# A change to a kernel

A Trainium2 kernel in raw Bass for eight cores. Each change is traced through the code before it is run; then its result is given, and at the end why.

## The inputs

From the reference program:

~~~python
D_MODEL = 1024
BATCH = 8
SEQ = 2048
DEPTH = 4
N_MIXERS = 3
N_A_LAYERS = (DEPTH + 2) // 3
N_B_LAYERS = (DEPTH + 1) // 3
N_C_LAYERS = DEPTH // 3
A_CHUNK = 128
A_GROUPS = 8
A_WIDTH = 3 * D_MODEL
A_GROUP_DIM = A_WIDTH // A_GROUPS
B_WIDTH = D_MODEL
B_WINDOWS = (2, 4, 8, 16)
B_GROUPS = len(B_WINDOWS)
B_GROUP_DIM = B_WIDTH // B_GROUPS
C_WIDTH = D_MODEL
C_KERNEL = 31
MLP_HIDDEN = 4 * D_MODEL
EPS = 1e-6
kernel_name = "interleaved_gmlp_pool_conformer_trunk"
def setup_inputs(seed: int = 0) -> dict:
    key = jax.random.key(seed)
    ks = iter(jax.random.split(key, 32))
    def nrm(shape, scale):
        return jax.random.normal(next(ks), shape, jnp.float32) * scale
    def gain(shape, noise=0.05):
        return 1.0 + nrm(shape, noise)
    na, nb, nc = N_A_LAYERS, N_B_LAYERS, N_C_LAYERS
    return {
        "x": nrm((BATCH, SEQ, D_MODEL), 1.0),
        "norm_mix": gain((DEPTH, D_MODEL)),
        "norm_mlp": gain((DEPTH, D_MODEL)),
        "norm_final": gain((D_MODEL,)),
        "a_w_in": nrm((na, D_MODEL, 2 * A_WIDTH), D_MODEL ** -0.5),
        "a_b_in": nrm((na, 2 * A_WIDTH), 0.01),
        "a_vn_g": gain((na, A_WIDTH)),
        "a_vn_b": nrm((na, A_WIDTH), 0.01),
        "a_w_s": nrm((na, A_GROUPS, A_CHUNK, A_CHUNK), A_CHUNK ** -0.5),
        "a_b_s": gain((na, A_GROUPS, A_CHUNK), 0.1),
        "a_w_out": nrm((na, A_WIDTH, D_MODEL), A_WIDTH ** -0.5),
        "b_w_in": nrm((nb, D_MODEL, B_WIDTH), D_MODEL ** -0.5),
        "b_w_grp": nrm((nb, B_GROUPS, B_GROUP_DIM, B_GROUP_DIM), B_GROUP_DIM ** -0.5),
        "b_b_grp": nrm((nb, B_GROUPS, B_GROUP_DIM), 0.01),
        "b_scale": gain((nb, B_WIDTH), 0.1),
        "b_w_out": nrm((nb, B_WIDTH, D_MODEL), B_WIDTH ** -0.5),
        "c_w_in": nrm((nc, D_MODEL, 2 * C_WIDTH), D_MODEL ** -0.5),
        "c_w_dw": nrm((nc, C_KERNEL, C_WIDTH), C_KERNEL ** -0.5),
        "c_b_dw": nrm((nc, C_WIDTH), 0.01),
        "c_ln_g": gain((nc, C_WIDTH)),
        "c_ln_b": nrm((nc, C_WIDTH), 0.01),
        "c_w_out": nrm((nc, C_WIDTH, D_MODEL), C_WIDTH ** -0.5),
        "m_w1": nrm((DEPTH, D_MODEL, MLP_HIDDEN), D_MODEL ** -0.5),
        "m_w2": nrm((DEPTH, MLP_HIDDEN, D_MODEL), MLP_HIDDEN ** -0.5),
    }
~~~

## The kernel

This version passes the check below. Parts that the changes do not touch are left out, as marked.

~~~python
import numpy as np
from contextlib import ExitStack
import concourse.bass as bass
import concourse.mybir as mybir
from concourse.bass_utils import run_bass_kernel_spmd
F32 = mybir.dt.float32
F32R = mybir.dt.float32r
BF16 = mybir.dt.bfloat16
AF = mybir.ActivationFunctionType
ALU = mybir.AluOpType
DSIZE = {F32: 4, F32R: 4, BF16: 2}
D = 1024
KC = 8
AW = 3072
ACJ = 24
HID = 4096
EPS = 1e-6
# ... lines 18 to 46 left out
def build_pvec(inp):
    pv = np.zeros((128, NPCOL), dtype=np.float32)
    def put(name, v):
        c = _cols(v)
        pv[:, PCOLS[name]:PCOLS[name] + c.shape[1]] = c
# ... lines 52 to 60 left out
    put("b_scale", inp["b_scale"][0])
    pv[:, PCOLS["c_mask"]:PCOLS["c_mask"] + 8] = np.arange(128)[:, None] % 8 == np.arange(8)[None, :]
# ... lines 63 to 68 stand in the diff
        self.lo, self.hi = lo, hi
        self.w = set()
        self.r = set()
        self.subs = []
        self.dead = False
        if lo is not None:
            keep = []
            for o in Res.live:
                if o.lo < hi and lo < o.hi:
                    self.r |= o.used()
                    o.kill()
                    if o.lo < lo:
                        keep.append(Res._rest(o, o.lo, lo))
                    if o.hi > hi:
                        keep.append(Res._rest(o, hi, o.hi))
                else:
                    keep.append(o)
            keep.append(self)
            Res.live = keep
    def used(self):
        u = self.w | self.r
        for x in self.subs:
            u |= x.used()
        return u
    def kill(self):
        self.dead = True
        for x in self.subs:
            x.kill()
    @staticmethod
    def _rest(o, lo, hi):
        n = Res()
        n.lo, n.hi, n.r, n.dead = lo, hi, o.used(), True
        return n
    def split(self, n):
        l = []
        for _ in range(n):
            x = Res()
            x.w, x.r = set(self.w), set(self.r)
            l.append(x)
        self.subs += l
        return l
class Lazy:
    def __init__(self, bank, f):
        self.bank, self.f = bank, f
    def get(self):
        return self.f(self.bank.phys)
class Bank(Res):
    def __init__(self):
        super().__init__()
        self.refs = []
        self.phys = None
    def v(self, f=lambda t: t[:]):
        return Lazy(self, f)
def _r(a):
    return a.get() if isinstance(a, Lazy) else a
def I(_method, *args, **kwargs):
# ... lines 125 to 130 stand in the diff
class Sched:
    ENGS = ("pe", "act", "dve", "pool", "sp")
# ... lines 133 to 143 left out
    def op(self, eng, fns, rd=(), wr=(), cost=0.1, dma=None, nbytes=0, table=None, after=(), tag="", port=False):
# ... lines 145 to 147 left out
        o.i, o.eng, o.fns, o.cost, o.dma, o.nbytes, o.table, o.tag = len(self.ops), eng, fns, cost, dma, nbytes, table, tag
        o.port = port or (eng == "pool" and dma is None)
# ... lines 150 to 186 left out
        order = {e: [] for e in self.ENGS}
# ... lines 188 to 277 left out
        self.order = order
        self.total = max(o.end for o in ops)
    def emit(self, block, banks):
# ... lines 281 to 331 left out
        def play(eng):
            def body(e):
# ... lines 334 to 337 left out
                for lst, o in plan[eng]:
# ... lines 339 to 345 left out
                    o.fns[-1](e).then_inc(sems[o.pos], 1 if o.dma is None else 16)
# ... lines 347 to 359 left out
def c_pe(n, cols=512):
    return n * (cols * 0.4167 + 1.5) * 1e-3 if cols >= 256 else n * 0.06
# ... lines 362 to 375 stand in the diff
    NT = S // 512
    nc = bass.Bass("TRN2", target_bir_lowering=False)
    es = ExitStack()
    Res.live = []
    sc = Sched(nc, es)
    kinds = sorted(set(l % 3 for l in layers))
    dram = {}
    def din(name, shape):
        dram[name] = nc.dram_tensor(name, list(shape), F32, kind="ExternalInput").ap()
# ... lines 385 to 396 left out
    if 2 in kinds:
# ... lines 398 to 400 left out
        din("c_b_dw", (D,))
        din("c_w_out", (1, 2, 128, 4096))
# ... lines 403 to 409 stand in the diff
    used = {}
    def place(name, shape, dt, off, nres):
        used[name] = used.get(name, 0) + 1
# ... lines 413 to 416 left out
    def pers(name, shape, dt, nres=1):
        t, rs, size = place(name, shape, dt, cur[0], nres)
        cur[0] += (size + 31) // 32 * 32
        return t, rs
    X_OFF = cur[0]
    xT, x_r = pers("xT", (128, KC, S), F32, KC * NT)
    x_part = {}
    def xr(kc, tt, cs=slice(0, 512)):
        return x_part[(kc, tt, cs.start)] if cs.stop - cs.start < 512 else x_r[kc * NT + tt]
# ... lines 426 to 430 left out
    pv, (pv_res,) = pers("pv", (128, NPCOL), F32)
    onesr, (onesr_res,) = pers("onesr", (128, 128), F32R)
# ... lines 433 to 440 stand in the diff
        sqb.append((t, nc.alloc_sbuf_tensor_at(f"sqr{i}", [128, 512], F32R, offset=r.lo), r))
    sacc, (sacc_r,) = pers("sacc", (128, 512), F32)
    acc1, (acc1_r,) = pers("acc", (128, 512), F32R)
    rsb = [pers(f"rs{i}", (128, 512), F32) for i in range(2)]
    Z0 = cur[0]
    def zone(name, shape, dt, off, nres=1):
        return place(name, shape, dt, Z0 + off, nres)[:2]
    def xzone(name, shape, dt, off, nres=1):
# ... lines 449 to 452 left out
    last_load = [None]
    w_ops = []
    def take_slot():
        i = ring_n[0] % NSLOT
        ring_n[0] += 1
        return ring[i]
    def load_w(name, idx, blk, view, after=(), parts=1):
        a, b = view
        t, r, key = take_slot()
        n = a * b // parts
        rs = r.split(parts) if parts > 1 else [r]
        for i in range(parts):
            last_load[0] = sc.op("pool", I("dma_start", out=t[:, i * n:(i + 1) * n], in_=dram[name][idx, blk, :, i * n:(i + 1) * n],
                                           max_dma_last_dim=8192), wr=[rs[i]], cost=0.95,
                                 dma=key if i == 0 else sc.dma_key(f"{name}_{idx}_{blk}_{i}"), nbytes=512 * n, after=after[i] if parts > 1 and after else after, tag="load")
            w_ops.append(last_load[0])
        return t[:, 0:a * b].rearrange("p (a b) -> p a b", a=a), rs if parts > 1 else r
    def sp_dma(name, out, in_, rd=(), wr=(), nbytes=0, after=()):
        return sc.op("sp", I("dma_start", out=out, in_=in_), rd=rd, wr=wr, cost=0.06, dma=sc.dma_key(name),
                     nbytes=nbytes, after=after, tag=name)
    sp_dma("params", pv[:], dram["pvec"], wr=[pv_res], nbytes=128 * NPCOL * 4)
    first_x = []
    def load_x(tt, qs=range(4), after=()):
# ... lines 476 to 481 left out
        for tt in range(1, NT):
            load_x(tt)
    sc.op("dve", I("memset", onesf[:], 1.0), wr=[onesf_res])
    sc.op("dve", I("tensor_scalar", out=onesr[:], in0=onesf[:], scalar1=1.0 / D, scalar2=None, op0=ALU.mult),
          rd=[onesf_res], wr=[onesr_res])
# ... lines 487 to 509 stand in the diff
              rd=rd + [eps_res], wr=wr, cost=c_act(n), table="lnexp", tag="ln")
        sc.op("act", I("activation", out=out, in_=out, func=AF.Exp, scale=-0.5), wr=wr, cost=c_act(n), table="lnexp", tag="exp")
# ... lines 512 to 514 left out
    def warm(n, after=()):
        bk = Bank()
        sc.op("pe", [MM(bk.v(lambda t: t[:, 0:128]), sel[:], sel[:], True, True) for _ in range(n)], rd=[sel_res], wr=[bk], cost=c_pe(n, 128),
              after=after, tag="warm")
    def rms(tt, dst=None, mode="pool", cs=slice(0, 512), after=()):
# ... lines 520 to 523 left out
        bk = Bank()
# ... lines 525 to 550 left out
    def scale_x(kc, tt, gcol, out, wr, eng):
        if eng == "act":
            return sc.op("act", I("activation", out=out, in_=xs(kc, tt), func=AF.Copy, scale=pv[:, gcol + kc:gcol + kc + 1]),
                  rd=[xr(kc, tt), pv_res], wr=wr, cost=c_act(), tag="xg")
# ... lines 555 to 659 stand in the diff
            self.gcol = PCOLS[f"norm_mix{l}"]
            self.bucol, self.vgcol, self.vbcol = PCOLS[f"a_bu{ia}"], PCOLS[f"a_vng{ia}"], PCOLS[f"a_vnb{ia}"]
            self.h = [None] * NT
# ... lines 663 to 671 stand in the diff
            wmb, (wmb_r,) = self.wmb = zone("a_wmb", (128, 8, 128), BF16, SM_OFF + 12 * KB)
            ws, (ws_r,) = zone("a_ws", (128, 8, 128), F32, off)
# ... lines 674 to 680 left out
            for half in range(2):
# ... lines 682 to 684 left out
                for cj in range(half * 12, half * 12 + 12):
                    g = cj // 3
                    j = g - half * 4
# ... lines 688 to 700 stand in the diff
                xv_r = [Res(X_OFF + vp * 4 * S + 4096 + c * 1024, X_OFF + vp * 4 * S + 5120 + c * 1024) for c in range(4) for vp in range(6)]
            def vr(tt, c, vp):
# ... lines 703 to 866 left out
            for tt in range(NT):
                if not first or tt not in (pair or (0,)):
                    for vp in range(6):
# ... lines 870 to 877 stand in the diff
                USP(tt)
# ... lines 879 to 881 left out
                elif pair and tt == 1:
                    load_x(2, (3,), after=last_sp)
# ... lines 884 to 889 stand in the diff
        def __init__(self, l):
            self.gcol = PCOLS[f"norm_mix{l}"]
            self.h = [None] * NT
            self.rs = {}
# ... lines 894 to 914 stand in the diff
                sc.op("act", I("activation", out=wgs[:, k, :], in_=wg[:, k, :], func=AF.Copy, scale=pv[:, bscol + k:bscol + k + 1]),
                      rd=[wg_r, pv_res], wr=[wgs_r[k]], cost=c_act(256), tag="wgs")
# ... lines 917 to 932 left out
            for hh in range(2):
                w_, wr_ = wo[hh]
                for j in range(4):
                    dc = hh * 4 + j
                    sc.op("pe", [MM(bk.v(lambda t, dc=dc: t[:, 2 * dc:2 * dc + 2]), w_[:, ec, j * 128:(j + 1) * 128], bp[:, ec, :],
# ... lines 938 to 961 stand in the diff
                hT, hr = h[tt]
                for hh in range(2):
                    w_, wr_ = load_w("b_w_in", 0, hh, (8, 512))
# ... lines 965 to 981 left out
            def P(tt):
                for g in range(4):
# ... lines 984 to 986 left out
                    for c in range(2):
                        ini, ri = (0.0, []) if tt == 0 else (carry[:, g, c:c + 1], [ca_r[g]])
                        sc.op("dve", I("tensor_tensor_scan", out=src[:, c, :], data0=t[:, c, 16:W], data1=t[:, c, 16 - wn:W - wn],
                                       initial=ini, op0=ALU.add, op1=ALU.subtract), rd=[tr] + ri, wr=[sr[c]], cost=1.15, port=True,
                              tag="scan")
# ... lines 992 to 998 stand in the diff
                    if tt == 0:
# ... lines 1000 to 1006 left out
            def S2(tt):
                for dc in range(KC):
                    bk = Bank()
                    hh = dc // 4
                    for half in ((0, 1, 2, 3),):
                        order = [(g, kk) for g in half for kk in range(2)]
                        sc.op("pe", [MM(bk.v(), wf[:, 2 * g + kk, dc * 128:(dc + 1) * 128], pl[(tt, g)][0][:, kk, :],
                                        g == 0 and kk == 0, g == 3 and kk == 1) for g, kk in order],
                              rd=[wf_r[2 * (2 * g + kk) + hh] for g, kk in order] + [pl[(tt, g)][1][kk] for g, kk in order],
                              wr=[bk], cost=c_pe(8), tag="S2")
# ... lines 1017 to 1022 stand in the diff
                    if h[tt + 1] is None:
                        self.norm(tt + 1)
# ... lines 1025 to 1030 stand in the diff
    class MixC:
        def __init__(self, l):
            self.gcol = PCOLS[f"norm_mix{l}"]
# ... lines 1034 to 1061 stand in the diff
            E += 128 + 1920
            mv, mv_r = zone("c_mv", (128, 16, 2), F32, E, 16)
# ... lines 1064 to 1090 left out
            def proj(Q, c0, nc_, s, w, wr_, yb, yr):
                bk = Bank()
# ... lines 1093 to 1107 stand in the diff
                    inv_sqrt(rr[:], crms_bk.v(lambda t: t[:, 0:32]), [crms_bk], [rr_r], 32)
                if Q == 0 and s < CRMS[-1]:
# ... lines 1110 to 1114 left out
            early = []
# ... lines 1116 to 1172 left out
            def ur(i, q):
                u_r = ub[i][1]
# ... lines 1175 to 1182 stand in the diff
            cms = {}
            built = {}
            def build(i, j):
                Q = stages[i][0]
                built[(i, j)] = taps(*units[i][j], *cms[Q], "dve" if j % 4 == 3 or i > 2 and j % 2 else "pool")
            for i, (Q, c0, nc_) in enumerate(stages):
                if c0 == 0:
                    w, wr_ = load_w("c_w_in", 0, Q, (8, 512))
# ... lines 1191 to 1230 left out
                bn(3, q)
# ... lines 1232 to 1238 stand in the diff
            for kc in range(3, KC):
                for tt in range(NT):
# ... lines 1241 to 1305 left out
            for qg in range(4):
# ... lines 1307 to 1311 left out
                for dc in range(0 if qg else 5, KC):
                    bk = Bank()
                    cwo(qg, dc, bk, 0, KC)
# ... lines 1315 to 1322 stand in the diff
    sc.dma_key("out")
    def store(tt, cs=slice(0, 512)):
        n = cs.stop - cs.start
        rs = None
        if final:
            rs = rms(tt, None, "pe" if n == 128 else "dve" if tt == NT - 2 else "pool", cs)
        parts = n < 512
# ... lines 1330 to 1334 left out
        def end():
            k = KC // 2 if n == 128 else 2
            for k0 in range(0, KC, k):
                rr = [xr(kc, tt, cs) for kc in range(k0, k0 + k)]
                x_ = xT[:, k0:k0 + k, tt * 512 + cs.start:tt * 512 + cs.stop]
                if final and parts:
                    sc.op("dve", I("tensor_tensor", out=x_, in0=x_, in1=rs[0].unsqueeze(1).broadcast_to([128, k, n]), op=ALU.mult),
                          rd=[rs[1]], wr=rr, cost=c_dve(k * n), port=True, tag="fin")
                elif final:
                    for kc in range(k0, k0 + k):
                        sc.op("dve", I("scalar_tensor_tensor", out=xs(kc, tt), in0=xs(kc, tt), scalar=pv[:, gain_f + kc:gain_f + kc + 1],
                                       in1=rs[0], op0=ALU.mult, op1=ALU.mult), rd=[rs[1], pv_res], wr=[xr(kc, tt)],
                              cost=c_dve(n), port=True, tag="fin")
                sc.op("sp", I("dma_start", out=out_d[tt, :, k0:k0 + k, cs], in_=x_), rd=rr, cost=0.06, dma="out", nbytes=128 * 4 * k * n,
                      tag="out")
        return end
    mixers = []
# ... lines 1352 to 1361 stand in the diff
    sc.schedule()
# ... lines 1363 to 1369 left out
def tiles(w, rows, cols):
    L, K, N = w.shape
    w = w.reshape(L, K // (128 * rows), rows, 128, N // cols, cols).transpose(0, 4, 1, 3, 2, 5)
    return w.reshape(L, -1, 128, rows * cols)
def in_maps_for(inp, x_shards, layers, final):
    f = lambda k: np.asarray(inp[k], dtype=np.float32)
    kinds = set(l % 3 for l in layers)
    shared = {"pvec": build_pvec(inp)}
# ... lines 1378 to 1387 left out
    if 2 in kinds:
# ... lines 1389 to 1392 left out
        for s in range(16):
            for j in range(3):
                for q in range(16):
                    lag = 16 * j + q - s
                    if 0 <= lag < CK:
                        taps[s, :, :, j, q] = wdw[CK - 1 - lag].reshape(128, 8).T
        shared["c_taps"] = taps.reshape(1, 128, 4, 32 * 48).transpose(0, 2, 1, 3)
# ... lines 1400 to 1407 stand in the diff
        m = dict(shared)
# ... lines 1409 to 1420 left out
~~~

## The check

Each version is built for the chip and then run in the instruction-level simulator with its race detector on. The run must end, and the outputs must be finite and agree with the reference within bounds. A version can fail by a data race, a semaphore race, a deadlock, NaN or inf, wrong values, a read of memory that it has not written, or a refusal by the build. The simulator fills memory that was never written with NaN and refuses most reads of bytes that still belong to an earlier tile.

## Change 1, to the kernel above

~~~diff
--- before.py
+++ after.py
@@ -63,6 +63,7 @@
     put("c_lng", inp["c_ln_g"][0])
     put("c_lnb", inp["c_ln_b"][0])
     return pv
+KORDER = (0, 4, 1, 5, 2, 6, 3, 7)
 class Res:
     live = []
     def __init__(self, lo=None, hi=None):
@@ -125,6 +126,8 @@
     return lambda e: getattr(e, _method)(*[_r(a) for a in args], **{k: _r(v) for k, v in kwargs.items()})
 def MM(out, lhsT, rhs, start, stop):
     return I("matmul", out, lhsT=lhsT, rhs=rhs, start=start, stop=stop)
+def MORE(out, lhsT, rhs, start, stop):
+    return I("matmul", out, lhsT=lhsT, rhs=rhs, start=start, stop=stop, skip_group_check=True)
 class Op:
     __slots__ = ("i", "eng", "fns", "deps", "cost", "dma", "nbytes", "banks", "table", "users", "left",
                  "ready", "start", "end", "pos", "val", "know", "tag", "port")
@@ -362,14 +365,14 @@
 def c_act(n=512):
     return 0.19 + n / 1250.0
 def c_dve(n=512, mode=1):
-    return 0.09 + n / (960.0 * mode)
+    return 0.155 + n / (960.0 * mode)
 def c_pool(n=512):
     return 0.2 + n / 400.0
 NSLOT = 5
 SLOT_ELEMS = 4096
 NSQ = 3
 KB = 1024
-HT_OFF = 54 * KB
+HT_OFF = 0
 SM_OFF = 70 * KB
 def build_program(S, layers, final):
     assert S % 512 == 0
@@ -403,7 +406,7 @@
         x_spill = nc.dram_tensor("x_spill", [NT, 128, 5, 512], F32, kind="Internal").ap()
     if layers:
         din("m_w1", (4, 8, 128, 4096))
-        din("m_w2", (4, 8, 128, 4096))
+        din("m_w2", (4, 16, 128, 2048))
     out_d = nc.dram_tensor("out", [NT, 128, KC, 512], F32, kind="ExternalOutput").ap()
     top = nc.sbuf_usable_end
     cur = [(nc.sbuf_base + 31) // 32 * 32]
@@ -433,8 +436,9 @@
     onesf, (onesf_res,) = pers("onesf", (128, 128), F32)
     ones1, (ones1_res,) = pers("ones1", (128, 128), F32R)
     sel, (sel_res,) = pers("sel", (128, 128), BF16)
-    epst, (eps_res,) = pers("epst", (128, 1), F32)
-    mhalf, (mh_res,) = pers("mhalf", (128, 4), F32)
+    small, (eps_res,) = pers("small", (128, 24), F32)
+    epst, mhalf, invc = small[:, 0:1], small[:, 4:8], small[:, 8:24]
+    mh_res, invc_r = Res(), Res()
     sqb = []
     for i in range(NSQ):
         t, (r,) = pers(f"sq{i}", (128, 512), F32)
@@ -487,23 +491,24 @@
     sc.op("dve", I("tensor_copy", out=ones1[:], in_=onesf[:]), rd=[onesf_res], wr=[ones1_res])
     sc.op("dve", I("memset", sel[:], 0.0), wr=[sel_res])
     sc.op("dve", I("memset", sel[0:1, :], 1.0), wr=[sel_res])
-    sc.op("dve", I("memset", epst[:], EPS), wr=[eps_res])
-    sc.op("pool", I("memset", mhalf[:], -0.5), wr=[mh_res])
+    sc.op("dve", I("memset", epst, EPS), wr=[eps_res])
+    sc.op("pool", I("memset", mhalf, -0.5), wr=[mh_res])
     rbn = [0]
     sqn = [0]
     def next_sq():
         sqn[0] += 1
         return sqb[sqn[0] % NSQ]
-    def sum_squares(tt, acc, acc_r, eng="pool", after=(), cs=slice(0, 512)):
+    def sum_squares(tt, acc, acc_r, eng="pool", after=(), cs=slice(0, 512), order=range(KC), run=None):
         n = cs.stop - cs.start
-        for kc in range(KC):
-            sq, sq_r = (sacc, sacc_r) if kc == 0 else next_sq()[::2]
+        run, run_r = run or (sacc, sacc_r)
+        for k, kc in enumerate(order):
+            sq, sq_r = (run, run_r) if k == 0 else next_sq()[::2]
             sc.op("act", I("activation", out=sq[:, cs], in_=xs(kc, tt)[:, cs], func=AF.Square),
                   rd=[xr(kc, tt, cs)], wr=[sq_r], cost=c_act(n), after=after, tag="sq")
-            if kc:
-                last = kc == KC - 1
-                sc.op(eng, I("tensor_tensor", out=acc[:, cs] if last else sacc[:, cs], in0=sacc[:, cs], in1=sq[:, cs], op=ALU.add),
-                      rd=[sq_r, sacc_r] if last else [sq_r], wr=[acc_r if last else sacc_r],
+            if k:
+                last = k == KC - 1
+                sc.op(eng, I("tensor_tensor", out=acc[:, cs] if last else run[:, cs], in0=run[:, cs], in1=sq[:, cs], op=ALU.add),
+                      rd=[sq_r, run_r] if last else [sq_r], wr=[acc_r if last else run_r],
                       cost=c_pool(n) if eng == "pool" else c_dve(n), port=True, tag="sqadd")
     def inv_sqrt(out, in_, rd, wr, n):
         sc.op("act", I("activation", out=out, in_=in_, func=AF.Ln, bias=epst[:, 0:1], scale=1.0),
@@ -555,105 +560,196 @@
         else:
             sc.op("dve", I("tensor_scalar", out=out, in0=xs(kc, tt), scalar1=pv[:, gcol + kc:gcol + kc + 1],
                            scalar2=None, op0=ALU.mult), rd=[xr(kc, tt), pv_res], wr=wr, cost=c_dve(512, 1.4), port=True, tag="xg")
-    def rmsnorm(tt, gcol, hT, hr, mode="pool", rs=None, after=()):
+    def rmsnorm_steps(tt, gcol, hT, hr, mode="pool", rs=None, after=(), order=range(KC)):
         rs, rs_r = rs or rms(tt, None, mode, after=after)
-        for kc in range(KC):
+        yield
+        for k, kc in enumerate(order):
             sc.op("dve", I("scalar_tensor_tensor", out=hT[:, kc, :], in0=xs(kc, tt),
                            scalar=pv[:, gcol + kc:gcol + kc + 1], in1=rs, op0=ALU.mult, op1=ALU.mult),
                   rd=[xr(kc, tt), rs_r, pv_res], wr=[hr[kc]], cost=c_dve(), port=True, tag="hT")
+            if k % 2:
+                yield
+    def run_all(steps):
+        for _ in steps or ():
+            pass
+    def rmsnorm(*args, **kwargs):
+        run_all(rmsnorm_steps(*args, **kwargs))
     def add_to_x(dc, tt, bk, cs=slice(0, 512)):
         sc.op("dve", I("tensor_tensor", out=xs(dc, tt)[:, cs], in0=bk.v(lambda t, cs=cs: t[:, cs]), in1=xs(dc, tt)[:, cs], op=ALU.add),
               rd=[bk], wr=[xr(dc, tt, cs)], cost=c_dve(cs.stop - cs.start), tag="xadd")
     def mix_h(i):
         return zone(f"hT{i}", (128, KC, 512), BF16, HT_OFF + 8 * KB * (i % 2), KC)
-    PLACES = {0: ((0, 8, 16, 30), (24, 26, 28, 38), (70, 74, 40), (78, 80, 82)),
-              1: ((54, 0, 8, 32), (50, 40, 42, 44), (46, 66), (52, 62, 64)),
-              2: ((0, 8, 16, 24), (46, 48, 50, 52), (32, 36, 62), (40, 42, 44))}
-    def mlp(l, after_tile, mode, last, setup):
+    H_BLK = 4
+    POOL_OFF = 32 * KB
+    POOL_N = 53
+    def c_fast(n=512):
+        return 0.09 + n / 1900.0
+    def mlp(l, nxt, last):
         gcol = PCOLS[f"norm_mlp{l}"]
-        p_h, p_rs, p_a, p_rl = PLACES[l % 3]
-        hT, aT, rl, rst, w = [], [], [], [], {}
-        def prep(tt):
-            hT.append(zone(f"mh{tt}", (128, KC, 512), BF16, p_h[tt] * KB, KC))
-            h, hr = hT[tt]
-            rst.append(zone(f"mrs{tt}", (128, 512), F32, p_rs[tt] * KB))
-            for kc in range(KC):
-                scale_x(kc, tt, gcol, h[:, kc, :], [hr[kc]], "dve" if kc % 2 else "act")
-            rms(tt, (rst[tt][0][:], rst[tt][1][0]), mode[tt])
-        def load(fb):
-            w[fb] = (load_w("m_w1", l, fb, (8, 512)),
-                     load_w("m_w2", l, fb, (4, 1024)))
-        def W1(fb, tt):
-            if fb == 0:
-                prep(tt)
-            if not aT:
-                rl.append(zone("rl0", (128, 512), F32, p_rl[0] * KB))
-                rl.extend(zone(f"rl{j}", (128, 512), F32, p_rl[j] * KB) for j in (1, 2))
-            if len(aT) <= an[0] < len(p_a):
-                aT.append(zone(f"aT{an[0]}", (128, 4, 512), BF16, p_a[an[0]] * KB, 4))
-            if fb not in w:
-                load(fb)
-            wa, wr_ = w[fb][0]
-            a, ar = act_of[(fb, tt)] = aT[an[0] % (3 if fb >= n_one else 2)]
-            an[0] += 1
-            h, hr = hT[tt]
-            for fc in range(4):
+        raw_first = l % 3 == 2
+        h, rst, A, w1 = {}, {}, {}, {}
+        first = [True]
+        pn = [22]
+        rsx_ = []
+        def tile():
+            off = POOL_OFF + pn[0] % POOL_N * KB
+            pn[0] += 1
+            t, (r,) = zone("m_t", (128, 512), BF16, off)
+            return t, r
+        def prep(tt, mode):
+            if raw_first and tt < 2:
+                h[tt] = mix_h4(tt)
+                hT, hr = h[tt]
+                for kc in range(KC):
+                    scale_x(kc, tt, gcol, hT[:, kc, :], [hr[kc]], "dve" if kc % 2 else "act")
+                rst[tt] = rms(tt, None, mode)
+                yield
+            else:
+                if tt == 2:
+                    rsx_.append(zone("m_rsx", (128, 512), F32, POOL_OFF + POOL_N * KB))
+                rs = rms(tt, (rsx_[0][0][:], rsx_[0][1][0]) if tt >= 2 else None, mode)
+                yield
+                h[tt] = mix_hall(tt) if l % 3 == 1 else mix_h4(tt)
+                yield from rmsnorm_steps(tt, gcol, *h[tt], rs=rs)
+        def G1(p, b, i):
+            if i % 2 == 0:
+                w1[(p, b, i // 2)] = load_w("m_w1", l, b * 2 + i // 2, (32, 128))
+            w, wr_ = w1[(p, b, i // 2)]
+            for n, t in ((0, 1), (1, 1), (0, 0), (1, 0)):
+                tt = 2 * p + t
+                hT, hr = h[tt]
                 bk = Bank()
-                for k0, k1 in ((0, 6), (6, 7), (7, 8)) if l % 3 == 2 and (fb, tt) == (0, 0) else ((0, 8),):
-                    w1_op[0] = sc.op("pe", [MM(bk.v(), wa[:, kc, fc * 128:(fc + 1) * 128], h[:, kc, :], kc == 0, kc == KC - 1)
-                                            for kc in range(k0, k1)], rd=[wr_] + hr[k0:k1], wr=[bk], cost=c_pe(k1 - k0), tag="W1")
-                r, (rr,) = rl[rn[0] % 3]
-                rn[0] += 1
-                sc.op("dve", I("scalar_tensor_tensor", out=r[:], in0=bk.v(), scalar=0.0, in1=rst[tt][0][:],
-                               op0=ALU.max, op1=ALU.mult), rd=[bk, rst[tt][1][0]], wr=[rr], cost=c_dve(), tag="relu")
-                sc.op("act", I("activation", out=a[:, fc, :], in_=r[:], func=AF.Square), rd=[rr], wr=[ar[fc]],
-                      cost=c_act(), tag="sqr")
-        def W2(fbs, tt, parts=((0, 512),)):
-            for p0, p1 in parts:
-                cs = slice(p0, p1)
-                for dc in range(KC):
-                    bk = Bank()
-                    for j, fb in enumerate(fbs):
-                        wb, wr_ = w[fb][1]
-                        a, ar = act_of[(fb, tt)]
-                        sc.op("pe", [MM(bk.v(lambda t, cs=cs: t[:, cs]), wb[:, fc, dc * 128:(dc + 1) * 128], a[:, fc, cs],
-                                        j == 0 and fc == 0, j == len(fbs) - 1 and fc == 3) for fc in range(4)],
-                              rd=[wr_] + ar, wr=[bk], cost=c_pe(4, p1 - p0), tag="W2")
-                    add_to_x(dc, tt, bk, cs)
-                while ends:
-                    ends.pop()()
-                if 7 in fbs:
-                    end = after_tile(tt, cs) if len(parts) > 1 else after_tile(tt)
-                    if end:
-                        ends.append(end)
-        an, rn, act_of, ends, w1_op = [0], [0], {}, [], [None]
-        n_one = 8 if l % 3 == 1 else 6
-        one = [(fb, tt) for fb in range(n_one) for tt in range(NT)]
-        W1(0, 0)
-        for i, (fb, tt) in enumerate(one):
-            if i + 1 < len(one):
-                W1(*one[i + 1])
-            elif n_one < 8:
-                an[0] = 2
-                W1(6, 0)
-            W2((fb,), tt)
-            if setup and (fb, tt) == (2, 0):
-                setup(HT_OFF, [w1_op[0]])
-        if n_one < 8:
-            load(7)
-            for tt in range(NT):
-                W1(7, tt)
-                if tt + 1 < NT:
-                    W1(6, tt + 1)
-                if last and tt == NT - 1:
-                    cuts = ((0, 256), (256, 384), (384, 512))
+                for k0, k1 in ((0, 6), (6, 7), (7, 8)) if raw_first and first[0] else ((0, KC),):
+                    sc.op("pe", [MM(bk.v(), w[:, (i % 2 * 2 + n) * KC + kc, :], hT[:, kc, :], kc == 0, kc == KC - 1)
+                                 for kc in range(k0, k1)], rd=[wr_] + hr[k0:k1], wr=[bk], cost=c_pe(k1 - k0), tag="W1")
+                if tt in rst:
+                    sc.op("dve", I("scalar_tensor_tensor", out=bk.v(), in0=bk.v(), scalar=0.0, in1=rst[tt][0],
+                                   op0=ALU.max, op1=ALU.mult), rd=[rst[tt][1]], wr=[bk], cost=c_dve(), tag="relu")
+                else:
+                    sc.op("act", I("activation", out=bk.v(), in_=bk.v(), func=AF.Relu), wr=[bk], cost=c_act(), tag="relu")
+                a, ar = A[(p, b, i, "A%d%d" % (t + 1, n + 1))] = tile()
+                sc.op("act", I("activation", out=a[:], in_=bk.v(), func=AF.Square), rd=[bk], wr=[ar], cost=c_act(), tag="sqr")
+            first[0] = False
+        def comb(out, o_r, x, x_r, y, y_r, op):
+            sc.op("dve", I("tensor_tensor", out=out, in0=x, in1=y, op=op), rd=[r for r in (x_r, y_r) if r is not o_r], wr=[o_r],
+                  cost=c_fast(), port=True, tag="comb")
+        def sums(p, b, i):
+            def get(k):
+                return A[(p, b, i, k)]
+            def put(k, x, y, op, to=None):
+                t, r = A[(p, b, i, k)] = to or tile()
+                comb(t[:], r, get(x)[0][:], get(x)[1], get(y)[0][:], get(y)[1], op)
+            put("S1", "A21", "A22", ALU.subtract)
+            put("m2", "A11", "S1", ALU.subtract)
+            put("m3", "A21", "A11", ALU.subtract, get("A21"))
+            put("n4", "A12", "m2", ALU.subtract)
+        def load2(b, d, plain=False):
+            t, r, key = take_slot()
+            last_load[0] = sc.op("pool", I("dma_start", out=t[:, 0:2048], in_=dram["m_w2"][l, b * 4 + d], max_dma_last_dim=8192), wr=[r],
+                                 cost=0.95, dma=key, nbytes=512 * 2048, tag="load")
+            w_ops.append(last_load[0])
+            v = {k: t[:, j * 512:(j + 1) * 512] for j, k in enumerate(("W11", "W12", "W21", "W22", "T1", "n2", "T4"))}
+            vr = dict(zip(v, r.split(7)))
+            if not plain:
+                comb(v["T1"], vr["T1"], v["W12"], vr["W12"], v["W11"], vr["W11"], ALU.subtract)
+                comb(v["W12"], vr["W12"], v["W22"], vr["W22"], v["W12"], vr["W12"], ALU.add)
+                comb(v["n2"], vr["n2"], v["W22"], vr["W22"], v["T1"], vr["T1"], ALU.add)
+                comb(v["T4"], vr["T4"], v["W21"], vr["W21"], v["n2"], vr["n2"], ALU.subtract)
+            return {k: v[k].rearrange("p (i c) -> p i c", i=4) for k in v}, vr
+        def G2(p, b, d):
+            w, wr_ = load2(b, d)
+            x11, x12, x21, x22 = ((d, 2 * p), (d + 4, 2 * p), (d, 2 * p + 1), (d + 4, 2 * p + 1))
+            a, f, e, g = Bank(), Bank(), Bank(), Bank()
+            def prod(bk, ak, wk, start, outs):
+                mm = MM if start else MORE
+                ts = [A[(p, b, i, ak)] for i in range(H_BLK)]
+                sc.op("pe", [mm(bk.v(), w[wk][:, i, :], ts[i][0][:], start and i == 0, i == H_BLK - 1) for i in range(H_BLK)],
+                      rd=[wr_[wk]] + [r for _, r in ts], wr=[bk], cost=c_pe(4), tag="W2")
+                for dc, tt in outs:
+                    add_to_x(dc, tt, bk)
+            prod(a, "A11", "W11", True, [x11])
+            prod(f, "A12", "W21", True, [x11])
+            prod(e, "m3", "W12", True, [x22])
+            prod(a, "m2", "n2", False, [x21])
+            prod(g, "n4", "W22", True, [x12])
+            prod(e, "A22", "T4", False, [x21])
+            prod(a, "S1", "T1", False, [x12, x22])
+        def plain_block(p, b):
+            ws = [load2(b, d, True) for d in range(4)]
+            for t in range(2):
+                tt = 2 * p + t
+                parts = ((0, 512),)
+                if t:
+                    parts = ((0, 256), (256, 384), (384, 512))
                     for dc in range(KC):
                         rs = xr(dc, tt).split(3)
-                        x_part.update(((dc, tt, c[0]), r) for c, r in zip(cuts, rs))
-                    W2((6, 7), tt, cuts)
-                    ends.pop()()
-                else:
-                    W2((6, 7), tt)
+                        x_part.update(((dc, tt, c[0]), r) for c, r in zip(parts, rs))
+                for p0, p1 in parts:
+                    cs = slice(p0, p1)
+                    for dc in range(KC):
+                        bk = Bank()
+                        w, wr_ = ws[dc % 4]
+                        for n in range(2):
+                            wk = f"W{n + 1}{dc // 4 + 1}"
+                            ts = [A[(p, b, i, "A%d%d" % (t + 1, n + 1))] for i in range(H_BLK)]
+                            sc.op("pe", [MM(bk.v(lambda v, cs=cs: v[:, cs]), w[wk][:, i, :], ts[i][0][:, cs], n == 0 and i == 0,
+                                            n == 1 and i == H_BLK - 1) for i in range(H_BLK)],
+                                  rd=[wr_[wk]] + [r for _, r in ts], wr=[bk], cost=c_pe(4, p1 - p0), tag="W2")
+                        add_to_x(dc, tt, bk, cs)
+                    while ends:
+                        ends.pop()()
+                    ends.append(nxt(tt, cs) if t else nxt(tt))
+            ends.pop()()
+        ends = []
+        work = []
+        def step(n=1):
+            for _ in range(n):
+                if work and next(work[0], work) is work:
+                    work.pop(0)
+        def gen_store(tt):
+            end = nxt(tt)
+            yield
+            end()
+        early = [prep(tt, "pool") for tt in range(2)]
+        yield early
+        for e in early:
+            run_all(e)
+        pipe = [(p, b) for p in range(2) for b in range(4)]
+        for i in range(H_BLK):
+            G1(0, 0, i)
+            sums(0, 0, i)
+        for j, (p, b) in enumerate(pipe):
+            more = j + 1 < len(pipe)
+            if (p, b) == (0, 0):
+                work.extend(prep(tt, "pool") for tt in (2, 3))
+            if (p, b) == (1, 0):
+                work.extend(gen_store(tt) if last else nxt.after_steps(tt) for tt in (0, 1))
+            for i in range(H_BLK):
+                plain = last and not more
+                if more and i < H_BLK - 1:
+                    G1(*pipe[j + 1], i)
+                if not plain:
+                    G2(p, b, i)
+                elif i == 0:
+                    while work:
+                        step()
+                    plain_block(p, b)
+                if more:
+                    if i == H_BLK - 1:
+                        G1(*pipe[j + 1], i)
+                    if not (last and j + 2 == len(pipe)):
+                        sums(*pipe[j + 1], i)
+                step()
+        while work:
+            step()
+        if not last and nxt:
+            for tt in (2, 3):
+                run_all(nxt.after_steps(tt))
+    def mix_h4(tt):
+        return zone(f"mh{tt}", (128, KC, 512), BF16, 8 * KB * tt, KC)
+    hall = nc.alloc_sbuf_tensor_at("hall", [128, KC, S], BF16, offset=Z0)
+    def mix_hall(tt):
+        return hall[:, :, tt * 512:(tt + 1) * 512], [Res(Z0 + kc * 2 * S + tt * 1024, Z0 + kc * 2 * S + tt * 1024 + 1024) for kc in range(KC)]
     class MixA:
         def __init__(self, l, ia):
             self.ia = ia
@@ -663,9 +759,10 @@
         def norm(self, tt, after=(), mode="pool"):
             self.h[tt] = mix_h(tt)
             rmsnorm(tt, self.gcol, *self.h[tt], mode=mode, after=after)
-        def after_tile(self, tt):
+        def after_steps(self, tt):
             if tt == 0:
-                self.norm(tt)
+                self.h[tt] = mix_h(tt)
+                yield from rmsnorm_steps(tt, self.gcol, *self.h[tt])
         def setup(self, off, after=()):
             ia = self.ia
             Sm, S_r = self.S = zone("a_S", (128, ACJ, 128), F32, SM_OFF, ACJ)
@@ -688,13 +785,13 @@
                     sc.op("dve", I("scalar_tensor_tensor", out=Sm[:, cj, :], in0=bk.v(lambda t, j=j: t[:, j * 128:(j + 1) * 128]),
                                    scalar=pv[:, self.vbcol + cj:self.vbcol + cj + 1], in1=bs[:, g, :], op0=ALU.mult, op1=ALU.add),
                           rd=[bk, bs_r, pv_res], wr=[S_r[cj]], cost=c_dve(128), tag="S")
-        def body(self, first):
+        def body(self, first, early):
             ia, h = self.ia, self.h
-            v, v_r = zone("a_v", (128, 4, AW), BF16, 0, 24)
-            bvb, bv_r = zone("a_bvb", (128, AW), BF16, 24 * KB, 6)
+            v, v_r = zone("a_v", (128, 4, AW), BF16, 22 * KB, 24)
+            bvb, bv_r = zone("a_bvb", (128, AW), BF16, 16 * KB, 6)
             st, st_r = zone("a_st", (128, 2, 4, 6, 6), F32, SM_OFF + 14 * KB, 48)
             sm, sm_r = zone("a_sm", (128, 2, 4, 4), F32, SM_OFF + 14 * KB + 1152, 8)
-            UOFF = 30 * KB
+            UOFF = 46 * KB
             pair = (0, 1) if first and NT >= 4 else ()
             if pair:
                 xb = xT[:].bitcast(BF16)
@@ -870,8 +967,7 @@
                         V(tt, vp, load_v(vp))
                     ST(tt)
                 if tt == 0:
-                    if first:
-                        self.setup(UOFF, after=third[:1])
+                    self.setup(UOFF, after=third[:1])
                     uT, u_r = zone("a_uT", (128, ACJ, 512), BF16, UOFF, ACJ)
                 if pair and tt == 0:
                     ST(1)
@@ -884,6 +980,9 @@
                     mid = lambda after: self.norm(2, after=after, mode="dve")
                 elif tt + 1 < NT:
                     self.norm(tt + 1, after=[late_u[0]])
+                else:
+                    for e in early:
+                        run_all(e)
                 WO(tt, mid)
     class MixB:
         W = 528
@@ -894,21 +993,24 @@
         def norm(self, tt):
             self.h[tt] = mix_h(tt)
             rmsnorm(tt, self.gcol, *self.h[tt], rs=self.rs.get(tt))
-        def after_tile(self, tt):
+        def after_steps(self, tt):
             if tt < 2:
-                self.norm(tt)
+                self.h[tt] = mix_h(tt)
+                yield from rmsnorm_steps(tt, self.gcol, *self.h[tt])
             else:
-                t, (r,) = zone(f"b_rs{tt}", (128, 512), F32, (50 + 2 * (tt - 2)) * KB)
+                t, (r,) = zone(f"b_rs{tt}", (128, 512), F32, (66 + 2 * (tt - 2)) * KB)
                 self.rs[tt] = rms(tt, (t[:], r), "pool" if tt == 2 else "dve")
+                yield
         def setup(self, off):
             bgcol, bscol = PCOLS["b_bgrp"], PCOLS["b_scale"]
             self.wf = zone("b_wf", (128, KC, 1024), BF16, SM_OFF, KC * 2)
             self.cb = zone("b_cb", (128, KC), F32, SM_OFF + 16 * KB)
             wf, wf_r = self.wf
             cb, (cb_r,) = self.cb
-            wgs, wgs_r = zone("b_wgs", (128, KC, 256), BF16, off, KC)
-            bp, (bp_r,) = zone("b_bp", (128, KC, 2), BF16, off + 4 * KB)
-            bf, (bf_r,) = zone("b_bf", (128, 3, KC), F32, off + 4 * KB + 32)
+            wgs, wgs_r, _ = take_slot()
+            wgs, wgs_r = wgs[:, 0:2048].rearrange("p (k c) -> p k c", k=KC), wgs_r.split(KC)
+            bp, (bp_r,) = zone("b_bp", (128, KC, 2), BF16, off)
+            bf, (bf_r,) = zone("b_bf", (128, 3, KC), F32, off + 32)
             wg, wg_r = load_w("b_w_grpT", 0, 0, (8, 256))
             wo = [load_w("b_w_out", 0, hh, (8, 512)) for hh in range(2)]
             for k in range(KC):
@@ -938,24 +1040,22 @@
                                     ec == 0, ec == KC - 1) for ec in range(KC)], rd=[wr_, bp_r], wr=[bk], cost=c_pe(8, 128), tag="cb")
             sc.op("dve", I("tensor_reduce", out=cb[:], in_=bk.v(lambda t: t[:, 0:16].rearrange("p (a b) -> p a b", b=2)),
                            axis=mybir.AxisListType.X, op=ALU.add), rd=[bk], wr=[cb_r], tag="cb")
-        def body(self, first):
+        def body(self, first, early):
             W = self.W
             h = self.h
             if first:
                 for tt in range(NT):
-                    self.after_tile(tt)
-            self.setup(45 * KB)
-            wf, wf_r = self.wf
-            cb, (cb_r,) = self.cb
+                    run_all(self.after_steps(tt))
             NP = 6
-            pext = [zone(f"b_px{i}", (128, 2, W), F32, 2 * W * 4 * i) for i in range(NP)]
-            o = 2 * W * 4 * NP
+            pext = [zone(f"b_px{i}", (128, 2, W), F32, 16 * KB + 2 * W * 4 * i) for i in range(NP)]
+            o = 16 * KB + 2 * W * 4 * NP
             win = [zone(f"b_w{i}", (128, 2, 512), F32, o + 4 * KB * i, 2) for i in range(3)]
             o += 12 * KB
-            pool_ = [zone(f"b_pl{i}", (128, 2, 512), BF16, o + 2 * KB * i, 2) for i in range(4)]
+            pool_ = [zone(f"b_pl{i}", (128, 2, 512), BF16, o + 2 * KB * i, 2) for i in range(6)]
+            o += 4 * KB
             fix = zone("b_fx", (128, 2, 16), F32, o + 8 * KB)
             carry, ca_r = zone("b_ca", (128, 4, 2), F32, o + 8 * KB + 128, 4)
-            assert o + 8 * KB + 160 <= 45 * KB
+            assert o + 8 * KB + 160 <= 65 * KB + 256
             pw = {}
             pl = {}
             def S1(tt):
@@ -992,7 +1092,7 @@
                     if tt + 1 < NT:
                         sc.op("act", I("activation", out=carry[:, g, :], in_=src[:, :, 511], func=AF.Copy), rd=sr, wr=[ca_r[g]],
                               cost=0.2, tag="carry")
-                    po, po_r = pool_[g]
+                    po, po_r = pool_[(tt * 4 + g) % 6]
                     pl[(tt, g)] = (po, po_r)
                     sc.op("dve", I("scalar_tensor_tensor", out=po[:], in0=src[:], scalar=1.0 / wn, in1=t[:, :, 16:W],
                                    op0=ALU.mult, op1=ALU.subtract), rd=sr + [tr], wr=po_r, cost=c_dve(1024), port=True, tag="pooled")
@@ -1017,6 +1117,9 @@
                     sc.op("dve", I("scalar_tensor_tensor", out=xs(dc, tt), in0=bk.v(), scalar=cb[:, dc:dc + 1], in1=xs(dc, tt),
                                    op0=ALU.add, op1=ALU.add), rd=[bk, cb_r], wr=[xr(dc, tt)], cost=c_dve(), tag="xadd")
             S1(0)
+            self.setup(65 * KB + 256)
+            wf, wf_r = self.wf
+            cb, (cb_r,) = self.cb
             P(0)
             for tt in range(NT):
                 if tt + 1 < NT:
@@ -1025,6 +1128,11 @@
                     S1(tt + 1)
                     if tt + 2 < NT and h[tt + 2] is None:
                         self.norm(tt + 2)
+                if tt in (1, 2):
+                    next(early[tt - 1])
+                elif tt == 3:
+                    for e in early:
+                        run_all(e)
                 S2(tt)
                 if tt + 1 < NT:
                     P(tt + 1)
@@ -1034,28 +1142,31 @@
             self.started = False
         def start(self):
             self.started = True
-            hh = [zone(f"c_h{i}", (128, 4, S), BF16, o * KB, 4) for i, o in enumerate((70, 16))]
-            self.h = [hh[kc // 4][0][:, kc % 4, :] for kc in range(KC)]
-            self.hr = [hh[kc // 4][1][kc % 4].split(NT) for kc in range(KC)]
+            self.hr = [[None] * NT for kc in range(KC)]
             _, r, _ = take_slot()
             self.acc = nc.alloc_sbuf_tensor_at("c_acc", [128, S], F32R, offset=r.lo)
             self.acc_r = r.split(NT)
-        def after_tile(self, tt):
+        def after_steps(self, tt):
             if not self.started:
                 self.start()
-            h = self.h
-            xg = [scale_x(kc, tt, self.gcol, h[kc][:, tt * 512:(tt + 1) * 512], [self.hr[kc][tt]], "act") for kc in range(KC)]
-            if tt < NT - 1:
-                sum_squares(tt, self.acc[:, tt * 512:(tt + 1) * 512], self.acc_r[tt])
-            else:
-                sum_squares(tt, self.acc[:, tt * 512:(tt + 1) * 512], self.acc_r[tt], "dve", after=[xg[5]])
+            h, hr = mix_hall(tt)
+            xg = []
+            for j, kc in enumerate(KORDER):
+                self.hr[kc][tt] = hr[kc]
+                xg.append(scale_x(kc, tt, self.gcol, h[:, kc, :], [hr[kc]], "act"))
+                if tt < 2 and j % 2:
+                    yield
+            acc = self.acc[:, tt * 512:(tt + 1) * 512]
+            sum_squares(tt, acc, self.acc_r[tt], "dve" if tt == NT - 1 else "pool", order=KORDER,
+                        run=(rsb[0][0], rsb[0][1][0]) if tt == NT - 1 else None)
             sp_dma(f"spill{tt}", x_spill[tt], xT[:, 3:8, tt * 512:(tt + 1) * 512], rd=[xr(kc, tt) for kc in range(3, 8)],
                    nbytes=128 * 5 * 2048)
-        def body(self, first):
+            yield
+        def body(self, first, early):
             if first:
                 for tt in range(NT):
-                    self.after_tile(tt)
-            h = [t.rearrange("p (n s) -> p s n", s=16) for t in self.h]
+                    run_all(self.after_steps(tt))
+            h = hall[:].rearrange("p k (n s) -> p k s n", s=16)
             E = 48 * KB
             rr, (rr_r,) = zone("c_r", (128, 32), F32, E)
             st, st_r = zone("c_st", (128, 16, 5, 6), F32, E + 128, 16)
@@ -1093,15 +1204,16 @@
                 norms = Q == 0 and s in CRMS
                 cut = ((0, 6), (6, 7), (7, 8)) if Q == 0 and s < 7 and not norms else ((0, 8),)
                 for k0, k1 in cut:
-                    fns = [MM(bk.v(lambda t: t[:, 0:2 * nc_]), h[kc][:, s, :],
-                              w[:, kc, :].rearrange("p (a c) -> p a c", a=2)[:, :, c0:c0 + nc_], kc == 0, kc == KC - 1)
-                           for kc in range(k0, k1)]
-                    rd, wr = [wr_] + [x for kc in range(k0, k1) for x in self.hr[kc]], [bk]
+                    fns = [MM(bk.v(lambda t: t[:, 0:2 * nc_]), h[:, kc, s, :],
+                              w[:, kc, :].rearrange("p (a c) -> p a c", a=2)[:, :, c0:c0 + nc_], kc == KORDER[0], kc == KORDER[-1])
+                           for kc in KORDER[k0:k1]]
+                    rd, wr = [wr_] + [x for kc in KORDER[k0:k1] for x in self.hr[kc]], [bk]
                     if norms:
                         n = CRMS.index(s) * 8
                         fns = [f for ab in zip(crms_fns[n:n + 8], fns) for f in ab]
                         rd, wr = rd + self.acc_r + [onesr_res], [bk, crms_bk]
-                    last_pe[0] = sc.op("pe", fns, rd=rd, wr=wr, cost=c_pe(k1 - k0, 2 * nc_) + 0.8 * norms, tag="cproj")
+                    last_pe[0] = sc.op("pe", fns, rd=rd, wr=wr, cost=c_pe(k1 - k0, 2 * nc_) + 0.8 * norms, after=crms if Q or s > 6 else (),
+                                       tag="cproj")
                     if norms:
                         crms.append(last_pe[0])
                 if norms and s == CRMS[-1]:
@@ -1175,8 +1287,8 @@
                 return u_r[q >= 4::2] if i == len(stages) - 1 else u_r
             def bn(i, q):
                 sc.op("dve", I("bn_stats", out=st[:, q, i, :], in_=ub[i][0][:, q, :]), rd=ur(i, q), wr=[st_r[q]], cost=c_dve(stages[i][2]), tag="cbn")
-            y[0] = zone("c_y0", (128, 32, 16, 8), BF16, 0, 4)
-            U_OFF = (0, 32, 54, 16)
+            y[0] = zone("c_y0", (128, 32, 16, 8), BF16, 70 * KB, 4)
+            U_OFF = (32, 54, 70, 0)
             stages = [(0, 0, 256), (1, 0, 256), (2, 0, 256), (3, 0, 192), (3, 192, 64)]
             units = [[(k, b) for k in range(c0 // 64, (c0 + nc_) // 64) for b in range(2)] for Q, c0, nc_ in stages]
             yt = yt_r = None
@@ -1232,7 +1344,7 @@
             warm(16, [last_pe[0]])
             u, (u_r,) = zone("c_u3b", (128, 16, 64), F32, U_OFF[3] * KB, 1)
             ub.append((u, u_r.split(4)))
-            zb = [zone(f"c_z{i}", (128, 4, 1024), BF16, (70 + 8 * i) * KB, 16) for i in range(2)]
+            zb = [zone(f"c_z{i}", (128, 4, 1024), BF16, (16 + 8 * i) * KB, 16) for i in range(2)]
             for j in range(2):
                 conv(4, *units[4][j], built[(4, j)], yt, yt_r)
             warm(48, [last_pe[0]])
@@ -1315,8 +1427,6 @@
                     cadd(qg, dc, bk)
             for b in norm_bufs:
                 b.r |= lent.used()
-    invc, (invc_r,) = pers("invc", (128, 16), F32)
-    Z0 = cur[0]
     for j in range(16):
         sc.op("pool", I("memset", invc[:, j:j + 1], 1.0 / (j + 1)), wr=[invc_r])
     gain_f = PCOLS["norm_final"]
@@ -1352,10 +1462,10 @@
     for l in layers:
         mixers.append(MixA(l, l // 3) if l % 3 == 0 else MixB(l) if l % 3 == 1 else MixC(l))
     for li, l in enumerate(layers):
-        mixers[li].body(li == 0)
         nxt = mixers[li + 1] if li + 1 < len(layers) else None
-        modes = {0: ("pool",) * 4, 1: ("dve", "dve", "dve", "pool"), 2: ("dve", "pool", "pool", "pool")}
-        mlp(l, nxt.after_tile if nxt else store, modes[l % 3], nxt is None, nxt.setup if isinstance(nxt, MixA) else None)
+        chan = mlp(l, nxt or store, nxt is None)
+        mixers[li].body(li == 0, next(chan))
+        run_all(chan)
     if not layers:
         for tt in range(NT):
             store(tt)()
@@ -1400,8 +1510,10 @@
         shared["c_b_dw"] = f("c_b_dw")[0]
         shared["c_w_out"] = tiles(f("c_w_out"), 8, 512)
     if layers:
-        shared["m_w1"] = tiles(f("m_w1"), 8, 512)
-        shared["m_w2"] = tiles(f("m_w2"), 4, 1024)
+        w1 = f("m_w1").reshape(-1, KC, 128, 4, 2, 2, 2, 128).transpose(0, 3, 5, 2, 6, 4, 1, 7)
+        shared["m_w1"] = w1.reshape(-1, 8, 128, 4096)
+        w2 = f("m_w2").reshape(-1, 4, 2, 4, 128, 2, 4, 128).transpose(0, 1, 6, 4, 2, 5, 3, 7)
+        shared["m_w2"] = w2.reshape(-1, 16, 128, 2048)
     shared = {k: np.ascontiguousarray(v) for k, v in shared.items()}
     maps = []
     for x in x_shards:
~~~

### Trace

1. Hunks in order, no judgement.
 - `KORDER`, `MORE` (matmul with `skip_group_check=True`), `c_dve` cost, `HT_OFF = 0`, `m_w2` now (4,16,128,2048).
 - `small` [128,24] replaces `epst`, `mhalf`, `invc`. `sum_squares` gains `order` and `run`.
 - `rmsnorm` becomes a generator, `rmsnorm_steps`.
 - `mlp` is rewritten: seven products per 2x2 block, four PSUM banks per `G2`, a 53 KiB rotating pool of 1 KiB tiles, generators `prep`, `work`, `step`.
 - `mix_h4`, `mix_hall` and `hall` hold normalised or only gain-scaled tiles from zone offset 0.
 - MixA, MixB and MixC get moved offsets, `after_steps` and `early`. The host layouts of `m_w1` and `m_w2` change.

2. Constants. `epst` is column 0, `mhalf` 4:8 and `invc` 8:24 of `small`. Each is written by its own memset or memsets under `eps_res`, `mh_res` or `invc_r`; the columns are disjoint. `bias=epst[:, 0:1]` of a [128,1] slice is legal. Nothing is lost here.

3. Does the host layout of w1 match `w[:, (i % 2 * 2 + n) * KC + kc, :]`? Hidden splits as (4,2,2,2,128). Transpose (0,3,5,2,6,4,1,7) gives block = b*2 + axis5 and row = (axis6, axis4, kc, c). The code uses axis5 = i//2, axis6 = i%2, axis4 = n, so hidden = b*1024 + n*512 + i*128 + c. For w2, block = b*4+d and row = (n, o, i, c), so the 512-wide pieces are W11, W12, W21, W22 over (hidden half, output half). Both agree with the device views.

4. Is the seven-product algebra right? `sums`: S1 = A21-A22, m2 = A11-S1, m3 = A21-A11, n4 = A12-m2. `load2`: T1 = W12-W11, W12' = W22+W12, n2 = W22+T1, T4 = W21-n2. These are the Winograd forms with the sign of inner index 2 flipped.
 - x11 = A11·W11 + A12·W21.
 - x21 gets (A11·W11 + m2·n2) + (m3·W12' + A22·T4).
 - x12 gets bank a with all three products, plus n4·W22.
 - x22 gets m3·W12' plus full bank a.
 Expanding x22: A11·W11 + m2·n2 + S1·T1 + m3·W12' = A21·W12 + A22·W22. All outputs are correct.

5. Continued accumulation: `prod(a, "m2", "n2", False, ...)` comes after `add_to_x` read bank a. The Trainium skill's PSUM page allows a synchronised read of a partial sum, and DVE reads do not change the written bits. Banks a, f, e, g are separate, and the later product lists `wr=[bk]` after the DVE `rd=[bk]`. The in-place relu in PSUM is fp32 with one PSUM tensor input, hence legal.

6. In-place weights and activations. T1 reads W12 before W12' overwrites it; m3 overwrites A21 after S1 read it. The last block skips `sums` through `not (last and j + 2 == len(pipe))`, so `plain_block` sees the original A21, and it loads with `plain=True`. Seven pieces of 512 make 3584 elements of a 4096-element slot.

7. Are h[2] and h[3] complete before `G1(1, 0, 0)` in program order? `Res` dependencies follow the order in which `sc.op` is called, so a matmul traced before the write cannot depend on it. The work is queued at j=0 as `prep(2)`, `prep(3)`, and `step()` advances one `next` per i, four per j. One prep needs these calls:
 - #1 `rms(...)`, then its own `yield`.
 - #2 `h[tt] = ...`, then the bare `yield` in `rmsnorm_steps`, which is reached even when `rs` is given.
 - #3 kc 0,1; #4 kc 2,3; #5 kc 4,5; #6 kc 6,7.
 - #7 exhaustion, which returns `work` and pops.
 For tt=3 that means #8 rms, #9 zone, #10 kc 0,1, #11 kc 2,3, #12 kc 4,5, #13 kc 6,7.

8. Trips: j=0 takes #1-4, j=1 takes #5-8, j=2 takes #9-12. At j=3, i=0, `if more and i < H_BLK - 1: G1(*pipe[j + 1], i)` runs with pipe[4] = (1,0), before any step of that trip. Its first entry is t=1, so tt = 3, and it reads `hT[:, kc, :]` for all eight kc. Tiles kc 6 and 7 are written only by #13, after G1(1,0,0) and G2(0,3,0). No other call advances `work` earlier: the `while work` drain stands only before `plain_block` and after the loop. The read is one step early, in every layer.

9. What do those bytes hold? In layer 0, `mh3` kc 6,7 lie at 30-32 KiB of the zone, inside `a_v` (22-46 KiB): finite bf16 values of another tensor. In layer 1, `mix_hall(3)` puts kc 6 at 27648-28672 and kc 7 at 31744-32768. `b_px2` covers 24832-29056 and `b_px3` covers 29056-33280, both F32. Read as bf16, every second element is the low half of an fp32, so its exponent bits are mantissa noise. About one in 256 of those has exponent 0xFF, which is inf or NaN, and many more are enormous.

10. Could this be a race instead? The stale read is followed by the write to `hr[6]`, which waits for the recorded read. The old `b_px` accesses precede S2(3), which precedes the x values that fed rms(3) and kc 0-5, which the matmul waits for. So the accesses look ordered, and the data is simply wrong. The bytes were written earlier, so the NaN fill does not apply; whether a plain overlapping allocation is refused at a read is not shown by the printed lines.

11. Consequence in layer 1: tt=3 is not in `rst`, so `AF.Relu` and `AF.Square` act on sums holding inf, NaN or huge values. `sums` then subtracts them (inf - inf), and `add_to_x` puts the result in x for tiles 2 and 3. From there it reaches the norms and the output.

12. Remaining places. `m_rsx` is shared by tt 2 and 3, but the preps run in sequence. Raw-mode `rst` of tiles 0 and 1 keeps both `rsb` buffers only through p=0, whose G1s end at j=2. The six `pool_` buffers rotate under `Res`, and `carry` is rewritten in place under `Res`. No second fault shows.

13. Weighing: the early read of kc 6,7 of tile 3 is certain on every schedule, since it lies in trace order. Layer 0 gives finite wrong numbers; layer 1 turns fp32 low halves into bf16 operands and should yield NaN or inf before any comparison. F and G are the nearest alternatives. The forecast is a failure by NaN or inf.

Verdict before the run: it produces NaN or inf (chance of passing: 10 in 100).

### Result

The version read memory that it had not written, or went out of bounds.

~~~text
RuntimeError: Attempt to read data for sbuf tensor mh3_179 (id: 142) accessed memory that's potentially conflicting with
  - a_v_66 (line 418, 
~~~

## Trying a fix

Steps 7 and 8 found it: `mh3_179` is tile 3's buffer, read by `G1(1, 0, 0)` before call 13 writes kc 6 and 7, over `a_v_66`. Draining there cures it. Behind it, `MixC.start` takes `acc`'s ring slot mid-loads, and `split` drops earlier pieces' uses; both are mended.

~~~diff
--- before.py
+++ after.py
@@ -105,5 +105,5 @@
         for _ in range(n):
             x = Res()
-            x.w, x.r = set(self.w), set(self.r)
+            x.w, x.r = set(self.w), self.used()
             l.append(x)
         self.subs += l
@@ -723,4 +723,7 @@
             if (p, b) == (0, 0):
                 work.extend(prep(tt, "pool") for tt in (2, 3))
+            if more and pipe[j + 1] == (1, 0):
+                while work:
+                    step()
             if (p, b) == (1, 0):
                 work.extend(gen_store(tt) if last else nxt.after_steps(tt) for tt in (0, 1))
@@ -1144,7 +1147,4 @@
             self.started = True
             self.hr = [[None] * NT for kc in range(KC)]
-            _, r, _ = take_slot()
-            self.acc = nc.alloc_sbuf_tensor_at("c_acc", [128, S], F32R, offset=r.lo)
-            self.acc_r = r.split(NT)
         def after_steps(self, tt):
             if not self.started:
@@ -1157,7 +1157,12 @@
                 if tt < 2 and j % 2:
                     yield
-            acc = self.acc[:, tt * 512:(tt + 1) * 512]
-            sum_squares(tt, acc, self.acc_r[tt], "dve" if tt == NT - 1 else "pool", order=KORDER,
-                        run=(rsb[0][0], rsb[0][1][0]) if tt == NT - 1 else None)
+            if tt == 2:
+                _, r, _ = take_slot()
+                self.acc = nc.alloc_sbuf_tensor_at("c_acc", [128, S], F32R, offset=r.lo)
+                self.acc_r = r.split(NT)
+            for t in () if tt < 2 else range(3) if tt == 2 else (tt,):
+                acc = self.acc[:, t * 512:(t + 1) * 512]
+                sum_squares(t, acc, self.acc_r[t], "dve" if t == NT - 1 else "pool", order=KORDER,
+                            run=(rsb[0][0], rsb[0][1][0]) if t == NT - 1 else None)
             sp_dma(f"spill{tt}", x_spill[tt], xT[:, 3:8, tt * 512:(tt + 1) * 512], rd=[xr(kc, tt) for kc in range(3, 8)],
                    nbytes=128 * 5 * 2048)
~~~

The drain traces call 13 before `G1(1, 0, 0)`, so all eight kc of tile 3 are written first. `c_acc` takes its slot at tile 2, after the last of layer 1's loads; the sums of tiles 0 and 1 wait until then, while x keeps those tiles. `split` only adds edges to earlier operations. The moved offsets of MixC rest partly on left-out lines, and a further hidden fault may sit there. Chance of passing: 66 in 100.

The patched version passed the check.

The pass confirms that draining `work` before `G1(1, 0, 0)` cures the refused read; the patched version was not run on a chip. The `acc` and `split` hunks were not tested alone, so neither is proven, and that the `split` loss does harm rests on left-out lines of `Sched.op`. The new `split` may add edges that are not needed.

## Why change 1 failed

The deciding rule comes from the code: dependencies follow the order of `sc.op` calls, so a read traced first cannot wait for a later write. Before the change, `W1(0, tt)` called `prep(tt)` whole before its matmuls, and `after_tile` for tiles of layer 1 came only after the last weight loads. A chip would be harmed too, since the matmul would multiply leftover `a_v` values as activations.

The trace in hindsight. The verdict named the wrong symptom: the run stopped in layer 0 on the refused read. Steps 7 and 8 decided it, and their count holds.

Step 10, "whether a plain overlapping allocation is refused at a read is not shown": false, the check says that most such reads are refused. Step 13, "should yield NaN or inf before any comparison": false, layer 1 is never reached. Step 13, "Layer 0 gives finite wrong numbers": false for this check, since the simulator refuses the read before layer 0 gives any wrong number from it.

Step 12, "No second fault shows": likely false, though no run showed it alone. `start()` takes a ring slot for `acc` at (1,0), while `G1` and `G2` go on calling `take_slot()` over five slots, so later loads overwrite the sums of tiles 0 and 1 before MixC reads them. The patched version takes the slot only at tile 2, after those loads. How `Sched.op` treats split resources is left out.

To carry over. When writes move into generators advanced by `step()`, count the advances, including bare and exhausting ones, up to the first read of the last piece. Most reads of an unwritten piece that lies over an earlier tensor are refused by the checker before their values matter.
